# A change to a kernel

A Trainium2 kernel in raw Bass. Each change is traced through the code before it is run; then its result is given, and at the end why.

## The inputs

From the reference program:

~~~python
D_MODEL = 1024
BATCH = 1
SEQ = 256
DEPTH = 2
DEC_BATCH = 8
DEC_SEQ = 4
PAST_LEN = 2048
PAGE_SIZE = 128
N_BRANCH = 4
BRANCH_WIDTH = D_MODEL // N_BRANCH
EPS = 1e-6
GLA_HEADS = 4
GLA_HEAD_K = BRANCH_WIDTH // GLA_HEADS // 2
GLA_HEAD_V = BRANCH_WIDTH // GLA_HEADS
GLA_GATE_RANK = 16
GLA_GATE_TAU = 16.0
GLA_CHUNK = 32
MLA_HEADS = 4
MLA_NOPE_DIM = 64
MLA_ROPE_DIM = 32
MLA_V_DIM = BRANCH_WIDTH // MLA_HEADS
MLA_Q_LORA = 256
MLA_KV_LORA = 128
ROPE_THETA = 10000.0
Q_BLOCK = 128
RWKV_HEADS = 4
RWKV_HEAD = BRANCH_WIDTH // RWKV_HEADS
RWKV_DECAY_LORA = 64
RWKV_A_LORA = 64
RWKV_GATE_LORA = 128
RWKV_LN_EPS = 64e-5
MLSTM_HEADS = 4
MLSTM_HEAD_QK = BRANCH_WIDTH // MLSTM_HEADS
MLSTM_HEAD_V = BRANCH_WIDTH // MLSTM_HEADS
MLSTM_CHUNK = 64
MEM_LEN = 256
CA_HEADS = 4
CA_HEAD_DIM = D_MODEL // CA_HEADS
D_FF = 2816
CONV_W = 3
GLA_SIZES = (GLA_HEADS * GLA_HEAD_K, GLA_HEADS * GLA_HEAD_K, GLA_HEADS * GLA_HEAD_V, GLA_GATE_RANK, GLA_HEADS * GLA_HEAD_V)
~~~

The reference program's inputs, by name, type and shape:

~~~text
x_prompt: float32 [1, 256, 1024]
x_sample: float32 [8, 4, 1024]
mem_prompt: float32 [1, 256, 1024]
cache_ckv: float32 [2, 160, 128, 128]
cache_kpe: float32 [2, 160, 128, 32]
page_table: int32 [8, 16]
cache_mem_k: float32 [2, 8, 256, 4, 256]
cache_mem_v: float32 [2, 8, 256, 4, 256]
state_gla: float32 [2, 8, 4, 32, 64]
state_rwkv: float32 [2, 8, 4, 64, 64]
state_rwkv_shift: float32 [2, 8, 1024]
state_mlstm_c: float32 [2, 8, 4, 64, 64]
state_mlstm_n: float32 [2, 8, 4, 64]
state_mlstm_m: float32 [2, 8, 4]
state_conv: float32 [2, 8, 2, 2816]
norm_pre_mix: float32 [2, 1024]
norm_post_mix: float32 [2, 1024]
norm_pre_ca: float32 [2, 1024]
norm_post_ca: float32 [2, 1024]
norm_pre_ffn: float32 [2, 1024]
norm_post_ffn: float32 [2, 1024]
w_in: float32 [2, 1024, 7352]
gla_w_gate2: float32 [2, 16, 128]
gla_b_gate: float32 [2, 128]
gla_norm: float32 [2, 64]
mla_norm_q: float32 [2, 256]
mla_norm_kv: float32 [2, 128]
mla_w_uq: float32 [2, 256, 384]
mla_w_uk: float32 [2, 4, 128, 64]
mla_w_uv: float32 [2, 4, 128, 64]
rwkv_mu: float32 [2, 1024]
rwkv_w0: float32 [2, 256]
rwkv_w2: float32 [2, 64, 256]
rwkv_a0: float32 [2, 256]
rwkv_a2: float32 [2, 64, 256]
rwkv_g2: float32 [2, 128, 256]
rwkv_k_k: float32 [2, 256]
rwkv_k_a: float32 [2, 256]
rwkv_r_k: float32 [2, 4, 64]
rwkv_ln_w: float32 [2, 256]
rwkv_ln_b: float32 [2, 256]
mlstm_i_bias: float32 [2, 4]
mlstm_f_bias: float32 [2, 4]
mlstm_norm: float32 [2, 256]
w_branch: float32 [2, 4, 256, 1024]
w_out: float32 [2, 1024, 1024]
ca_norm_mem: float32 [2, 1024]
ca_w_q: float32 [2, 1024, 1024]
ca_w_k: float32 [2, 1024, 1024]
ca_w_v: float32 [2, 1024, 1024]
ca_w_o: float32 [2, 1024, 1024]
ffn_w_up: float32 [2, 1024, 5632]
ffn_conv_w: float32 [2, 3, 2816]
ffn_conv_b: float32 [2, 2816]
ffn_w_down: float32 [2, 2816, 1024]
~~~

## The kernel

This version passes the check below. Parts that the changes do not touch are left out, as marked.

~~~python
from contextlib import ExitStack
import numpy as np
import concourse.bass as bass
from concourse import mybir
F32 = mybir.dt.float32
I32 = mybir.dt.int32
ALU = mybir.AluOpType
ACT = mybir.ActivationFunctionType
AX = mybir.AxisListType
P = 128
D = 1024
KD = D // P
L = 2
TP, NB, TS = 256, 8, 4
NS = NB * TS
N = TP + NS
PAGES, PAGE = 16, 128
# ... lines 18 to 23 left out
CH = 64
NCH = TP // CH
TT = [(0, 128), (128, 128), (256, NS)]
EXT = 1 + TP + NB * (1 + TS)
# ... lines 28 to 30 left out
SCALE_MLA = 96.0 ** -0.5
SCALE_CA = 256.0 ** -0.5
GQ, GK, GR, CQ, CKV, MIX1, SPARE, MQ, MK, MO, RW = 0, 1, 2, 4, 6, 7, 8, 9, 11, 13, 15
# ... lines 34 to 55 left out
NCON = _v
# ... lines 57 to 63 stand in the diff
MIXING = [("gate", *MIX[0]), ("gate", *MIX[1])]
for _k, _dn in enumerate(MIX):
# ... lines 66 to 72 left out
IN_FIRST = len(IN_ORDER)
IN_ORDER += [j for j in range(NF) if j not in IN_ORDER and j != SPARE]
def plan():
    tiles, at = [], 0
    def add(stage, index, n, reader, hold=False):
        nonlocal at
        tiles.append((stage, index, at, n, reader))
        if not hold:
            at += n
# ... lines 82 to 107 left out
TILES, NBLOCK = plan()
# ... lines 109 to 120 left out
BANK = [bank_of(g) for g in range(len(TILES))]
PREV = [max((h for h in range(g) if BANK[h] == BANK[g]), default=None) for g in range(len(TILES))]
# ... lines 123 to 130 stand in the diff
def block_done(end):
    return max(g + 1 for g, t in enumerate(TILES) if t[2] < end)
def slot_done(s):
    return block_done((s + 1) * SLOT)
STAGES = {
# ... lines 136 to 160 left out
TIMES = {series: {"norm_squares": KD, "norm_applied": KD, "norm_gained": KD, "norm_early": KD - 1}.get(series, 1)
         for series in STAGES}
PLACE = {stage: k * TIMES[series] for series, stages in STAGES.items() for k, stage in enumerate(stages)}
EACH = {series: len(stages) * TIMES[series] for series, stages in STAGES.items()}
for _n, _names in (
        (1, "halo first_scaled ca_ot"),
        (5, "gate_made"),
        (2, "ca_max ca_o ca_oc ca_p ca_pn ca_pt ca_ptc ca_s conv_halo mla_max mla_ol mla_olc mla_p mla_pn mla_pt mla_ptc mla_s"),
        (3, "rw_bg rw_bgc rw_pair rw_pairm"),
        (4, "ca_max_s ca_p_s ca_pn_s ca_pt_s ca_pts ml_b ml_e ml_s ml_w mla_max_s mla_maxt mla_nm mla_ols mla_os mla_ot mla_p_s mla_pt_s "
# ... lines 171 to 183 stand in the diff
    EACH.update(dict.fromkeys(_names.split(), _n))
# ... lines 185 to 191 stand in the diff
            return ctx.enter_context(nc.sbuf_tensor(name, shape, dt))
        sems = {}
        def S(name):
            name = SERIES.get(name, name)
            if name not in sems:
                sems[name] = ctx.enter_context(nc.semaphore(name))
            return sems[name]
        now = [0]
        def at(name, n=1):
            return S(name), n + PLACE.get(name, 0) + now[0] * EACH[SERIES.get(name, name)]
        def before(name, n=1):
            return S(name), n + PLACE.get(name, 0) + (now[0] - 1) * EACH[SERIES.get(name, name)]
# ... lines 204 to 208 left out
        X = sb("x_residual", [P, KD, N])
        H = sb("h_normed", [P, KD, N])
        O = sb("o_branches", [P, KD, N])
        SQ = sb("squares", [P, KD, N])
        PR = sb("projected", [P, RW, N])
        RE = sb("rwkv_projected", [P, 8, EXT])
# ... lines 215 to 221 stand in the diff
        def carve(word, *shape):
            n = int(np.prod(shape))
            assert word + n <= WORK, (word, n)
            a = work[:, word:word + n]
            if len(shape) == 2:
                a = a.rearrange("p (a b) -> p a b", a=shape[0])
            elif len(shape) == 3:
                a = a.rearrange("p (a b c) -> p a b c", a=shape[0], b=shape[1])
            return a, word + n
        def C(name, n=None, rows=P, r0=0):
            n = {"ident": P, "ones": P}.get(name, 1) if n is None else n
            return con[r0:r0 + rows, CON[name]:CON[name] + n]
        def V(name, j=0, rows=P):
            return vec[0:rows, now[0], VEC[name] + j:VEC[name] + j + 1]
        def M(name, a, b, r0=0, r1=P):
# ... lines 237 to 259 stand in the diff
        g_cum, w0 = carve(w0, N)
        g_eb, w0 = carve(w0, N)
        g_enb, w0 = carve(w0, N)
        g_ebe, w0 = carve(w0, N)
        g_q, w0 = carve(w0, N)
        g_k, w0 = carve(w0, N)
# ... lines 266 to 272 stand in the diff
        g_s0, w0 = carve(w0, NB, 64)
        g_s1, _ = carve(g0, NB, 64)
        m_cqn, w0 = carve(g0, 2, N)
        m_qn, w0 = carve(w0, 2, N)
# ... lines 277 to 283 stand in the diff
        m_qp, w0 = carve(w0, N)
# ... lines 285 to 290 stand in the diff
        m_p = [sqf[:, i * 1024:(i + 1) * 1024].rearrange("p (h s) -> p h s", h=4) for i in range(2)]
        m_pt, _ = carve(g0, 2, 4, P)
        m_mx, m_nm, m_sum, m_rec = ([sqf[:, 2048 + 8 * k + 4 * i:2052 + 8 * k + 4 * i] for i in range(2)] for k in range(4))
        m_ps = sqf[:, 0:512]
        m_pts = sqf[:, 512:1024].rearrange("p (i r) -> p i r", i=4)
        m_own = sqf[:, 1024:1024 + P]
        m_po = sqf[:, 1152:1152 + NS]
        m_pot = sqf[0:NS, 1280:1280 + P]
        m_os = work[:, g0 + 2048:g0 + 2304]
        m_selr = sqf[:, 1408:1440]
        m_row = sqf[0:1, 1536:1536 + P]
# ... lines 302 to 309 stand in the diff
        l_nm = l_fe[:, 0:N]
        l_b = prf[:, 3 * EXT:3 * EXT + N]
        L_WE, L_EM, L_WI, L_SO = 0, N, 2 * N, 2 * N + NS
        l_rows = prf[:, 3 * EXT + N:3 * EXT + N + 2 * N + NS + NB]
        assert 3 * EXT + 3 * N + NS + NB <= MIX1 * N
        l_g, w0 = carve(m_end, N)
        l_mo, w0 = carve(w0, 1 + NB)
        l_m0, w0 = carve(w0, NB)
        assert L_WORK + 8500 <= m_end
        w0 = L_WORK
        l_gw, w0 = carve(w0, 24)
        l_kw, w0 = carve(w0, 3, 256)
        l_w, w0 = carve(w0, 4, 416)
        l_vb, w0 = carve(w0, 2, NB * 64)
        l_c0, w0 = carve(w0, 2, NB * 64)
        l_n0, w0 = carve(w0, 2, NB)
        l_nq, w0 = carve(w0, 2, NS)
        l_so, w0 = carve(w0, 2, NB)
        l_qw, w0 = carve(w0, 2, NS)
        l_den, w0 = carve(w0, 2, N)
        l_h, w0 = carve(w0, 2, N)
        l_r, w0 = carve(w0, 2, N)
        l_cp, w0 = carve(w0, 2, 64)
        l_np, l_end = carve(w0, 2)
        r_tw, w0 = carve(0, N)
        r_sg, w0 = carve(w0, N)
        r_s, w0 = carve(w0, 2, N)
        r_a, w0 = carve(w0, 2, N)
        r_g, w0 = carve(w0, 2, N)
        r_kk, w0 = carve(w0, 2, N)
        r_t, w0 = carve(w0, 2, N)
        r_cs, w0 = carve(w0, 2, N)
        r_csx, w0 = carve(w0, 2, N)
        r_cse, w0 = carve(w0, 2, N)
        r_rk, w0 = carve(w0, 2, N)
        r_al, w0 = carve(w0, 2, N)
        r_be, w0 = carve(w0, 2, N)
        r_ka, w0 = carve(w0, 2, N)
        r_rh, w0 = carve(w0, 2, N)
        r_bo, w0 = carve(w0, 2, N)
        r_d = work[:, w0 - 5 * 2 * N:w0 - 5 * 2 * N + 8 * (EXT - 1)].rearrange("p (a b) -> p a b", a=8)
        r_tok, w0 = carve(w0, 4, 256)
# ... lines 352 to 359 left out
        r_bv, w0 = carve(w0, 256)
        r_gt, w0 = carve(w0, 2, P)
        r_u, w0 = carve(w0, 256)
        r_st, w0 = carve(w0, 2, 64)
        r_s0, w0 = carve(w0, 2, NB * 64)
        r_uv = prf[:, 0:1024].rearrange("p (h n) -> p h n", h=2)
        r_tok2, w0 = carve(w0, 4, 256)
        r_bv2, w0 = carve(w0, 256)
        r_gt2, w0 = carve(w0, 2, P)
        assert l_end <= w0
        r_sh, w0 = carve(w0, 8, 1 + NB)
# ... lines 371 to 375 left out
        RW_BANKS = ((4, 5), (2, 3), (1, 2))
# ... lines 377 to 390 left out
        c_mem, w0 = carve(0, KD, MEM)
        c_mkt, w0 = carve(w0, KD, MEM)
        c_mv, w0 = carve(w0, 2, D)
# ... lines 394 to 401 left out
        c_pts, w0 = carve(w0, NB, 2, P)
        c_mx, w0 = carve(w0, 8)
        c_nm, w0 = carve(w0, 8)
        c_sum, w0 = carve(w0, 8)
        c_rec, w0 = carve(w0, 8)
        c_mx_s, w0 = carve(w0, NB)
        c_nm_s, w0 = carve(w0, NB)
        c_sum_s, w0 = carve(w0, NB)
        c_rec_s, w0 = carve(w0, NB)
        c_p = [sqf[:, i * 1024:(i + 1) * 1024].rearrange("p (h s) -> p h s", h=4) for i in range(2)]
        c_pt1, w0 = carve(w0, 2, 4, P)
# ... lines 413 to 415 left out
        f_f, w0 = carve(0, KF, N)
        f_a, w0 = carve(w0, 2, EXC)
        f_c, w0 = carve(w0, 2, EXC - 2)
        f_s, w0 = carve(w0, KF, 2 * NB)
        f_o, w0 = carve(w0, KF, 2 * (1 + NB))
# ... lines 421 to 432 left out
        def read_done(eng, stage):
            g = tiles_of(stage)[-1][0]
            eng.wait_ge(*at("bank_read_" + READER[g], READ_NO[g]))
        class Steps:
            def __init__(self, eng, chain):
                self.eng, self.chain, self.n = eng, chain, {}
            def __call__(self, ins, signal=None):
                name = SERIES.get(signal or self.chain, signal or self.chain)
                self.n[name] = self.n.get(name, 0) + 1
                own = self.n[name] - now[0] * EACH.get(name, 0)
# ... lines 443 to 445 left out
                self.eng.wait_ge(S(name), self.n[name])
        dq = {}
        def dma(eng, name, dst, src):
            dq[name] = dq.get(name, 0) + 16
            eng.dma_start(dst, src).then_inc(S(name), 16)
        def dram(layer, name, group=t_in):
            return group[name][layer]
        def cache(eng, layer, b):
# ... lines 454 to 461 stand in the diff
                for k in range(KD):
                    sp.dma_start(X[:, k, :], t_in["x"][:, k, :]).then_inc(S(f"load_x{k}"), 16)
                sp.dma_start(pages[:, :], t_in["pages"]).then_inc(S("load_pages"), 16)
                for layer in range(L):
                    now[0] = layer
                    def slot(s):
                        if s >= RING:
                            sp.wait_ge(*at("gemm_done", slot_done(s - RING)))
                        elif layer:
                            sp.wait_ge(*before("gemm_done", slot_done(next(r for r in range(NSLOT - RING, NSLOT) if r % RING == s))))
                        sp.dma_start(ring[:, s % RING, :], t_in["w"][layer, s, :, :]).then_inc(S(f"slot_full{s % RING}"), 16)
                    for s in range(N_IN):
                        if s or layer:
                            slot(s)
                        if s == RING - 1:
                            if layer == 0:
                                sp.dma_start(con[:, NCON1:], t_in["const"][:, NCON1:]).then_inc(S("load_con"), 16)
                                sp.wait_ge(S("load_pages"), 16)
# ... lines 480 to 489 stand in the diff
                            sp.wait_ge(*at("mla_pv", slot_after[s] + 1))
                        slot(s)
                for k in range(KD):
                    sp.wait_ge(*at("post_ffn_done", k + 1))
                    sp.dma_start(t_out["y"][:, k, :], X[:, k, :]).then_inc(S("store_y"), 16)
                sp.wait_ge(S("store_y"), 16 * KD)
            @block.gpsimd
            def _(pool):
                dma(pool, "load_shift", r_hs[:, :, :], dram(0, "shift"))
                added = 0
                for layer in range(L):
# ... lines 501 to 523 left out
                    dma(pool, "stores", dram(layer, "ckv", t_out), m_ck[:, :])
# ... lines 525 to 533 stand in the diff
                    dma(pool, "load_ml", l_c0[:, :, :], dram(layer, "ml_c"))
# ... lines 535 to 553 left out
                    for i in range(2 * NB):
# ... lines 555 to 557 left out
                        elif i >= MEM_SLOTS:
                            j = i - MEM_SLOTS
                            pool.wait_ge(*at("ca_ss_s", j + 1) if j < NB else at("ca_o_s", j - NB + 1))
                        src = t_in["mem_k" if i < NB else "mem_v"][layer, i % NB]
# ... lines 562 to 576 left out
            def _(pe):
                for layer in range(L):
                    now[0] = layer
                    mm = nc.tensor.matmul
                    def add(out, lhs, rhs):
                        return mm(out, lhs, rhs, start=False, stop=True, skip_group_check=True)
                    def put(out, lhs, rhs):
                        return mm(out, lhs, rhs, start=True, stop=True, skip_group_check=True)
                    def turn(out, in_):
                        k = in_.shape[0]
                        return nc.tensor.transpose(out, in_, ident[0:k, 0:k])
# ... lines 588 to 599 left out
                    def fill(blocks):
                        for i in range(filled[0], filled[0] + blocks):
                            (g, t), k = late[i // KD], i % KD
                            if k == 0:
                                bank_free(g)
                            slot_here(t[2] + k)
                            last = mm(ps[:, BANK[g], 0:N], block_of(t[2] + k), H[:, k, :], start=k == 0, stop=k == KD - 1)
                            if k == KD - 1:
                                last.then_inc(S("gemm_done"), 1)
                        filled[0] += blocks
# ... lines 610 to 634 left out
                    def mix(until):
                        for g, t, k in mixture[mixed[0]:until]:
                            d, n = t[1]
                            if k == 0:
                                bank_free(g)
                                if t[0] == "up" and d == 0 and n >= 2:
                                    pe.wait_ge(*at("ml_done" if n == 3 else "rw_done"))
                            slot_here(t[2] + k)
                            last = mm(ps[:, BANK[g], 0:N], block_of(t[2] + k), H[:, k, :] if t[0] == "gate" else O[:, 2 * n + k, :],
                                      start=k == 0, stop=k == t[3] - 1)
                            if k == t[3] - 1:
                                last.then_inc(S("gemm_done"), 1)
                        mixed[0] = until
# ... lines 648 to 676 left out
                            part(*tiles[-1], k).then_inc(S("gemm_done" if k == KD - 1 else norm + "_early"), 1)
# ... lines 678 to 688 left out
                    put(ps[0:4, 5, 0:N], C("ident", 8, 8)[:, F_AT:F_AT + 4], PR[0:8, MIX1, :]).then_inc(S("ml_f"), 1)
# ... lines 690 to 699 left out
                    last.then_inc(S("gemm_done"), 1)
# ... lines 701 to 737 left out
                    for b in range(NB):
                        j = TP + b * TS
                        for h, r, out in o_heads:
# ... lines 741 to 749 stand in the diff
                    last.then_inc(S("gla_ss"), 1)
                    fill(12)
# ... lines 752 to 766 left out
                    last.then_inc(S("mla_ql"), 1)
# ... lines 768 to 783 left out
                    for qt in range(2):
# ... lines 785 to 788 left out
                        last.then_inc(S("mla_pt"), 1)
# ... lines 790 to 795 left out
                        last.then_inc(S("mla_ol"), 1)
# ... lines 797 to 799 left out
                    for b in range(NB):
                        g, f = b // 2, b % 2
                        add(ps[0:NS, 2, NS * g:NS * g + NS], m_qz[:, g, 32 * f:32 * f + 32], m_ck[:, TP:N])
                    for b in range(NB):
# ... lines 804 to 825 stand in the diff
                        turn(ps[0:1, 2, 0:P], m_top[:, g:g + 1]).then_inc(S("mla_topt"), 1)
# ... lines 827 to 839 stand in the diff
                        for b in (2 * g, 2 * g + 1):
                            c = P + P * (b % 2)
# ... lines 842 to 848 stand in the diff
                    def outputs(g):
                        pe.wait_ge(*at("mla_os", g + 1))
# ... lines 851 to 886 stand in the diff
# ... lines 887 to 890 left out
                    pe.wait_ge(*at("ml_exp"))
# ... lines 892 to 908 left out
                    for hp in range(2):
                        if hp:
                            pe.wait_ge(*at("ml_em"))
                        for h in (2 * hp, 2 * hp + 1):
                            bias = ps[:, (4, 5, 1, 2)[h], :]
# ... lines 914 to 917 left out
                            add(bias[:, 256:416], sel, l_nm[0:4, P:N]).then_inc(S("ml_b"), 1)
# ... lines 919 to 1257 left out
            def _(act):
# ... lines 1259 to 1262 left out
                for layer in range(L):
# ... lines 1264 to 1266 left out
                    def copy(out, in_, signal=None):
                        step(A(out, in_, ACT.Copy), signal)
                    def wait(name, n=1):
                        act.wait_ge(*at(name, n))
# ... lines 1271 to 1276 left out
                    def squares(name, src, gained, sq=SQ, after=None, ks=range(KD)):
                        for k in ks:
                            if after:
                                wait(after, k + 1)
                            elif name == "pre_mix" and layer:
                                act.wait_ge(*before("post_ffn_done", k + 1))
# ... lines 1283 to 1290 left out
                    def into(stage, dst, name=None):
                        for g, t in tiles_of(stage):
# ... lines 1293 to 1295 left out
                            src = ps[:, BANK[g], 0:N]
# ... lines 1297 to 1307 left out
                    for g, t in tiles_of("in")[EARLY:]:
                        tile_ready(g)
                        j, src = t[1], ps[:, BANK[g], :]
# ... lines 1311 to 1315 left out
                    def late_out():
                        g, t = next(late)
                        tile_ready(g)
                        j, src = t[1], ps[:, BANK[g], :]
                        if j >= RW:
                            if j == RW:
                                wait("halo")
                            step(A(ext_prompt(RE[:, j - RW, :]), src[:, 0:TP], ACT.Copy))
                            copy(ext_sample(RE[:, j - RW, :]), per_batch(src[:, TP:N], TS), "bank_read_act")
                        else:
                            copy(PR[:, j, :], src[:, 0:N], "bank_read_act")
# ... lines 1327 to 1329 left out
                    for g, t in tiles_of("in_tok"):
# ... lines 1331 to 1338 left out
                        else:
                            for j in range(4):
# ... lines 1341 to 1347 stand in the diff
                    wait("gla_ss")
                    step(A(g_ra, ps[:, 2:4, 0:N], ACT.Ln, bias=eps, scale=1.0 / 64))
                    step(A(g_ra, g_ra, ACT.Exp, scale=-0.5), "gla_r")
                    wait("mla_ss")
                    step(A(m_rr[:, 0, :], ps[:, 4, 0:N], ACT.Ln, bias=eps, scale=1.0 / 256))
                    step(A(m_rr[:, 1, :], ps[:, 5, 0:N], ACT.Ln, bias=eps, scale=1.0 / 128))
# ... lines 1354 to 1359 stand in the diff
                        nk = (qt + 1) * P
                        wait("mla_max", qt + 1)
                        for h in range(4):
                            c = h % 2 * 256
                            step(A(m_p[qt][:, h, 0:nk], ps[:, 2 * qt + h // 2, c:c + nk], ACT.Exp, bias=m_nm[qt][:, h:h + 1],
                                   scale=SCALE_MLA, accum_out=m_sum[qt][:, h:h + 1]), "mla_p" if h == 3 else None)
                    late_out()
                    late_out()
                    for qt in range(2):
                        wait("mla_pt", qt + 1)
# ... lines 1370 to 1372 left out
                        wait("mla_ol", qt + 1)
                        copy(m_ol[:, :, qt * P:(qt + 1) * P], ps[:, qt, :].rearrange("p (h t) -> p h t", h=4), "mla_olc")
# ... lines 1375 to 1402 stand in the diff
                    def gates_made(*raw):
# ... lines 1404 to 1596 left out
            def _(dve):
                step = Steps(dve, "dve_step")
                for layer in range(L):
                    now[0] = layer
                    v = nc.vector
                    def wait(name, n=1):
                        dve.wait_ge(*at(name, n))
# ... lines 1604 to 1610 left out
                    def stt(out, a, s, b, op0, op1, signal=None):
                        step(v.scalar_tensor_tensor(out, a, s, b, op0, op1), signal)
                    def copy(out, in_, signal=None):
                        step(v.tensor_copy(out, in_), signal)
                    def fill(out, value, signal=None):
                        step(v.memset(out, value), signal)
                    MUL, ADD, SUB, MAX, MIN = ALU.mult, ALU.add, ALU.subtract, ALU.max, ALU.min
# ... lines 1618 to 1621 left out
                    def scaled_late(name, tiles):
                        wait(name + "_rstd")
                        for k in range(KD):
                            if k < KD - 1:
                                wait(name + "_early", k + 1)
                            else:
                                wait("gemm_done", tiles[-1][0] + 1)
# ... lines 1629 to 1642 left out
                    for g, t in in_tiles:
                        wait("gemm_done", g + 1)
# ... lines 1645 to 1649 left out
                    ts(g_t1, ps[:, 4, 0:N], V("gla_b"), None, ADD)
# ... lines 1651 to 1656 stand in the diff
                    tt(chunks(g_t2), bc(chunks(g_cum)[:, :, CH - 1:CH], [P, NCH, CH]), chunks(g_cum), SUB)
# ... lines 1658 to 1725 left out
                    for qt in range(2):
                        nk = (qt + 1) * P
                        wait("mla_p", qt + 1)
# ... lines 1729 to 1750 stand in the diff
                    ts(ext_sample(l_ie[0:4]), smp(PR[0:4, MIX1, :]), V("i_bias", 0, 4), None, ADD)
                    wait("load_m0", 16)
                    copy(per_batch(l_ie[0:4, 1 + TP:EXT], 1 + TS)[:, :, 0:1], l_m0[0:4, :].rearrange("p (b o) -> p b o", o=1))
                    wait("ml_log")
# ... lines 1755 to 1769 left out
                    tt(per_batch(rows[:, L_WE + TP:L_WE + N], TS), smp(l_g[0:4]), bc(nm_end, [4, NB, TS]), ADD)
# ... lines 1771 to 1779 stand in the diff
                        copy(m_row.rearrange("p (k q) -> p k q", k=4),
# ... lines 1781 to 1788 stand in the diff
                        copy(m_pot, ps[0:NS, 2, 2 * P:3 * P])
                        copy(m_pts, ps[:, 3, :].rearrange("p (i r) -> p i r", i=4), "mla_pts")
                        wait("mla_pv", 2 * g + 2)
                        step(v.reciprocal(m_recs, ps[:, 2, 384:385]))
                        ts(m_selr, C("sel_own", 32), m_recs, None, MUL)
                        copy(m_os, ps[:, 2, P:3 * P], "mla_os")
                        wait("mla_ot", g + 1)
# ... lines 1796 to 1803 stand in the diff
                    copy(l_gw[0:NS, 16:24], ps[0:NS, 0, 16:24], "ml_gw")
                    for i, (c0, n) in enumerate(TT):
# ... lines 1806 to 1825 left out
                    def up_out():
                        k, (g, t) = next(ups)
                        d, n = t[1]
                        wait("gemm_done", g + 1)
# ... lines 1830 to 2088 left out
    def put(name, a):
        c[:a.shape[0], CON[name]:CON[name] + a.shape[1]] = a
# ... lines 2091 to 2112 left out
    part, half, tok = row // 32, row // 16 % 2, row % TS
# ... lines 2114 to 2120 left out
        at = CON["sel_p"] + h // 2 * P + h % 2 * 64
# ... lines 2122 to 2148 left out
    kr = w[:, o_mla + 384:o_mla + 416]
# ... lines 2150 to 2154 left out
    parts = [feat[:IN_FIRST * KD], wide(tok), feat[IN_FIRST * KD:]]
# ... lines 2156 to 2169 left out
def kernel(**inputs):
# ... lines 2171 to 2188 left out
    for name, src in (("w0", "rwkv_w0"), ("a0", "rwkv_a0"), ("k_k", "rwkv_k_k"), ("k_a", "rwkv_k_a"), ("ln_w", "rwkv_ln_w"),
                      ("ln_b", "rwkv_ln_b"), ("ml_norm", "mlstm_norm"), ("norm_q", "mla_norm_q")):
# ... lines 2191 to 2211 left out
    mat("wa", i["rwkv_w2"])
# ... lines 2213 to 2219 stand in the diff
    a["mem_v"] = np.ascontiguousarray(mv.transpose(0, 1, 3, 2, 4)).reshape(L, NB, P, 2 * D)
    a["gla"] = np.ascontiguousarray(i["state_gla"].reshape(L, NB, P, 64).transpose(0, 2, 1, 3))
# ... lines 2222 to 2230 left out
    t_in = {k: nc.dram_tensor("in_" + k, t.shape, mybir.dt.from_np(t.dtype), kind="ExternalInput").ap()
# ... lines 2232 to 2243 left out
    mm = tok(o["ml_m_ps"])
# ... lines 2245 to 2255 left out
~~~

## The check

Each version is built for the chip and then run in the instruction-level simulator with its race detector on. The run must end, and the outputs must be finite and agree with the reference within bounds. A version can fail by a data race, a semaphore race, a deadlock, NaN or inf, wrong values, a read of memory that it has not written, or a refusal by the build. The simulator fills memory that was never written with NaN and refuses most reads of bytes that still belong to an earlier tile.

## Change 1, to the kernel above

~~~diff
--- before.py
+++ after.py
@@ -57,7 +57,8 @@
 NCON1 = CON["ident"]
 SLOT = 16
 RING = 5
-ROW = 160
+PAIR = 2 * P
+GROUP = 4 * PAIR
 GEMM_BANKS = 4
 EARLY = 3
 MIX = [(d, n) for n in (0, 1, 3, 2) for d in range(KD)]
@@ -123,8 +124,6 @@
 def tiles_of(*stages):
     return [(g, t) for g, t in enumerate(TILES) if t[0] in stages]
 N_IN = next(t[2] for t in TILES if t[0] == "gate") // SLOT
-KV_OWN = 4
-KV_LENT = (4, 5, 6)
 assert N_IN % RING == 3
 def gate_read(d, n):
     return READ_NO[next(g for g, t in tiles_of("gate") if t[1] == (d, n))]
@@ -171,13 +170,12 @@
             "mla_pts mla_top mla_topt rw_st"),
         (5, "rw_ds rw_u rw_uc"),
         (6, "rw_tok rw_tokc"),
-        (8, "ca_o_s ca_ss_s mixed mla_pv page_scores rotated_packed"),
+        (8, "ca_o_s ca_ss_s mixed mla_pv page_scores"),
         (12, "rows_free"),
         (11, "rw_off rw_t rw_x rw_xc rw_y"),
         (16, "load_conv load_gla load_m0 load_mat load_mem load_rw load_shift stores_conv"),
         (22, "conv conv_state gelu"),
         (32, "load_ml stores_mem"),
-        (40, "pages_copied pages_turned"),
         (48, "stores_rw"),
         (64, "stores"),
         (80, "stores_ml")):
@@ -185,7 +183,7 @@
 EACH.update({"gemm_done": len(TILES), "bank_read_act": READER.count("act"), "bank_read_dve": READER.count("dve")})
 EACH.update({f"slot_full{k}": 16 * len(range(k, NSLOT, RING)) for k in range(RING)})
 EACH.update({f"ca_full{k}": 16 * len(range(k, 2 * NB, MEM_SLOTS)) for k in range(MEM_SLOTS)})
-EACH.update({f"kv_full{b}": 16 * PAGES for b in range(NB)})
+EACH.update({f"kv_full{b}": 32 * PAGES for b in range(NB)})
 def program(nc, t_in, t_out):
     with ExitStack() as ctx:
         def sb(name, shape, dt=F32):
@@ -215,7 +213,7 @@
         VT = sb("values_by_token", [P, 3, 512])
         RS = sb("rstd", [P, N])[:, :]
         r_hs = sb("rwkv_last_rows", [P, 8, NB])
-        WORK = 17960
+        WORK = 18208
         L_WORK = 8640
         work = sb("work", [P, WORK])
         ps = ctx.enter_context(nc.psum_tensor("banks", [P, 8, 512], F32))
@@ -237,23 +235,22 @@
             return mat[r0:r1, MAT[name] + a:MAT[name] + b]
         ident = C("ident")
         eps, eps_r, one = C("eps"), C("eps_r"), C("one")
-        kv, w0 = [], 0
-        for i in range(KV_OWN):
-            a, w0 = carve(w0, PAGES, ROW)
-            kv.append([a])
         slots = ring[:, :, :].rearrange("p a b -> p (a b)")
-        def lend(word, n):
-            return slots[:, word:word + n * ROW].rearrange("p (g r) -> p g r", g=n)
-        kv.append([lend(4 * SLOT * P, 12), lend(3 * SLOT * P + KD * P, 4)])
-        kv.append([lend(0, PAGES)])
-        kv.append([lend(PAGES * ROW, PAGES)])
-        kv.append(kv[0])
-        def page_of(b, p):
-            part = 0 if p < kv[b][0].shape[1] else 1
-            return kv[b][part][:, p - part * kv[b][0].shape[1], :]
-        kv_after = {4: SLOT * (N_IN - 3), 5: SLOT * (N_IN - 1), 6: SLOT * (N_IN - 1) + KD}
-        slot_after = {N_IN: 4, N_IN + 1: 4, N_IN + 2: 5, N_IN + 3: 6, N_IN + 4: 6}
-        g0 = w0
+        sqf = SQ[:, :, :].rearrange("p a b -> p (a b)")
+        of = O[:, :, :].rearrange("p a b -> p (a b)")
+        def groups(tile, word):
+            return [tile[:, w:w + GROUP].rearrange("p (i k) -> p i k", i=4) for w in range(word, word + 4 * GROUP, GROUP)]
+        own = [groups(work, 4 * GROUP * k) for k in range(3)]
+        lent = [groups(slots, 3 * SLOT * P), groups(slots, 0)]
+        kv = own + lent[:1] + own + lent[1:]
+        kr = [of[:, 4 * N:4 * N + 512], of[:, 4 * N + 512:4 * N + 1024], work[:, 12 * GROUP:12 * GROUP + 512], sqf[:, 1792:2304]]
+        def latents(b, j):
+            return kv[b][j][:, :, 0:P]
+        def turned(b, j):
+            return kv[b][j][:, :, P:PAIR]
+        slot_after = {N_IN: 3, N_IN + 1: 3, N_IN + 2: 7, N_IN + 3: 7}
+        S_BANK = (4, 5, 0, 1)
+        g0 = 12 * GROUP + 512 - 2304
         g_t1, w0 = carve(g0, N)
         g_t2, w0 = carve(w0, N)
         g_t3, w0 = carve(w0, N)
@@ -266,7 +263,6 @@
         g_ke, w0 = carve(w0, N)
         g_ktok, w0 = carve(w0, 3, P)
         g_att, w0 = carve(w0, 3, 512)
-        sqf = SQ[:, :, :].rearrange("p a b -> p (a b)")
         g_vb = sqf[:, 0:4 * NB * 64].rearrange("p (h n) -> p h n", h=4)
         g_st, w0 = carve(w0, NCH + 1, 64)
         g_ra, w0 = carve(w0, 2, N)
@@ -277,7 +273,6 @@
         m_rr, w0 = carve(w0, 2, N)
         m_ta, w0 = carve(w0, N)
         m_tb, w0 = carve(w0, N)
-        m_kt, _ = carve(g0, 4, 512)
         m_ck, w0 = carve(w0, N)
         m_cktok, w0 = carve(w0, 3, P)
         m_kp, w0 = carve(w0, N)
@@ -285,6 +280,7 @@
         m_ql, w0 = carve(w0, 4, N)
         m_qz, w0 = carve(w0, NB // 2, 96)
         m_qpz, w0 = carve(w0, NB // 2, 288)
+        m_sq, _ = carve(w0, 3, N)
         m_ol, w0 = carve(w0, 4, N)
         m_top, w0 = carve(w0, NB // 2)
         m_otop, m_end = carve(w0, NB // 2)
@@ -302,8 +298,6 @@
         m_tops = sqf[0:1, 1664:1664 + NS]
         m_sums = sqf[:, 1700:1702]
         m_recs = sqf[:, 1702:1703]
-        m_krt = sqf[:, 1792:2304]
-        m_kr = [O[:, :, :].rearrange("p a b -> p (a b)")[:, 4 * N + i * 512:4 * N + (i + 1) * 512] for i in range(2)]
         prf = PR[:, :, :].rearrange("p a b -> p (a b)")
         l_x, l_t = O[:, 2, :], O[:, 3, :]
         l_fe, l_ie, l_me = (prf[:, k * EXT:(k + 1) * EXT] for k in range(3))
@@ -454,8 +448,11 @@
             at_b = [eng.value_load(pages[0:1, b * PAGES + p:b * PAGES + p + 1], min_val=0, max_val=POOL - 1)
                     for p in range(PAGES)]
             for p, page in enumerate(at_b):
+                i, j = p // 4, p % 4
                 src = t_in["pool"][layer, bass.ds(page, 1)].rearrange("g p a -> (g p) a")
-                eng.dma_start(page_of(b, p), src).then_inc(S(f"kv_full{b}"), 16)
+                eng.dma_start(kv[b][j][:, i, :], src).then_inc(S(f"kv_full{b}"), 16)
+                src = t_in["rotated"][layer, bass.ds(page, 1)].rearrange("g p a -> (g p) a")
+                eng.dma_start(kr[b % 4][32 * j:32 * j + 32, i * P:(i + 1) * P], src).then_inc(S(f"kv_full{b}"), 16)
         with nc.Block() as block:
             @block.sync
             def _(sp):
@@ -480,10 +477,11 @@
                             else:
                                 sp.wait_ge(*before("gemm_done", len(TILES)))
                                 sp.wait_ge(*before("stores_conv", 16))
-                        for b in {4: [0], 6: [1], 8: [2, 3]}.get(s, []):
+                                sp.wait_ge(*before("post_ffn_done", KD))
+                        for b in {4: [0], 7: [1]}.get(s, []):
                             cache(sp, layer, b)
-                    for b in (4, 6):
-                        sp.wait_ge(*at("gemm_done", block_done(kv_after[b])))
+                    for b, signal, n in ((2, "mla_ql", 1), (4, "mla_pv", 1), (6, "mla_pv", 3)):
+                        sp.wait_ge(*at(signal, n))
                         cache(sp, layer, b)
                     for s in range(N_IN, NSLOT):
                         if s in slot_after:
@@ -525,9 +523,13 @@
                     dma(pool, "stores", dram(layer, "kpe", t_out), m_kp[0:32, :])
                     if layer == 0:
                         pool.wait_ge(S("load_pages"), 16)
-                    pool.wait_ge(*at("gemm_done", block_done(kv_after[5])))
+                    pool.wait_ge(*at("gemm_done", block_done(SLOT * (N_IN - 3))))
+                    pool.wait_ge(*at("mla_pt", 2))
+                    cache(pool, layer, 3)
+                    pool.wait_ge(*at("mla_pv", 2))
                     cache(pool, layer, 5)
-                    pool.wait_ge(*at("mla_pv", 1))
+                    pool.wait_ge(*at("gemm_done", block_done(SLOT * (N_IN - 1))))
+                    pool.wait_ge(*at("page_scores", 4))
                     cache(pool, layer, 7)
                     pool.wait_ge(*at("mla_done"))
                     pool.wait_ge(*at("stores", 64))
@@ -741,9 +743,9 @@
                             last = add(out[:, j:j + TS], g_s0[r, b, :], g_q[r, j:j + TS])
                     last.then_inc(S("gla_o"), 1)
                     pe.wait_ge(*at("mla_sq"))
-                    mm(ps[:, 4, 0:N], C("ones"), O[:, 5, :], start=True, stop=False)
-                    mm(ps[:, 4, 0:N], C("ones"), O[:, 6, :], start=False, stop=True)
-                    put(ps[:, 5, 0:N], C("ones"), O[:, 7, :]).then_inc(S("mla_ss"), 1)
+                    mm(ps[:, 4, 0:N], C("ones"), m_sq[:, 0, :], start=True, stop=False)
+                    mm(ps[:, 4, 0:N], C("ones"), m_sq[:, 1, :], start=False, stop=True)
+                    put(ps[:, 5, 0:N], C("ones"), m_sq[:, 2, :]).then_inc(S("mla_ss"), 1)
                     pe.wait_ge(*at("gla_sq"))
                     for j in range(2):
                         last = put(ps[:, 2 + j, 0:N], C("blk64", P), SQ[:, j, :])
@@ -804,22 +806,16 @@
                         g, f = b // 2, b % 2
                         last = add(ps[0:NS, 2, NS * g:NS * g + NS], m_qpz[0:32, g, P * f:P * f + 32], m_kp[0:32, TP:N])
                     last.then_inc(S("mla_own"), 1)
-                    def turns(b, j):
-                        n = 5 * b + j
-                        if j == 0:
-                            pe.wait_ge(*at("rotated_packed", b + 1))
-                        if n >= 2:
-                            pe.wait_ge(*at("pages_copied", n - 1))
-                        for i in range(4):
-                            src = page_of(b, 4 * i + j - 1)[:, 0:P] if j else m_kr[b % 2][:, i * P:(i + 1) * P]
-                            last = turn(ps[:, 4 + n % 2, i * P:(i + 1) * P], src)
-                        last.then_inc(S("pages_turned"), 1)
                     def scores(b):
                         g, f = b // 2, b % 2
-                        pe.wait_ge(*at("pages_copied", 5 * b + 5))
-                        mm(ps[:, g % 2, :], m_qpz[:, g, P * f:P * f + P], m_krt, start=f == 0, stop=True, skip_group_check=True)
+                        bank = S_BANK[g]
+                        if b == 4:
+                            pe.wait_ge(*at("mla_olc", 2))
+                        pe.wait_ge(*at(f"kv_full{b}", 32 * PAGES))
+                        mm(ps[:, bank, :], m_qpz[:, g, P * f:P * f + P], kr[b % 4], start=f == 0, stop=True, skip_group_check=True)
                         for j in range(4):
-                            last = add(ps[32 * j:32 * j + 32, g % 2, :], m_qz[:, g, 32 * f:32 * f + 32], m_kt[:, j, :])
+                            last = add(ps[32 * j:32 * j + 32, bank, :].rearrange("p (i k) -> p i k", i=4),
+                                       m_qz[:, g, 32 * f:32 * f + 32], turned(b, j))
                         last.then_inc(S("page_scores"), 1)
                     def maxima(g):
                         pe.wait_ge(*at("mla_top", g + 1))
@@ -827,13 +823,12 @@
                     def maxima_back(g):
                         pe.wait_ge(*at("mla_max_s", g + 1))
                         turn(ps[:, 2, P:P + 1], m_row).then_inc(S("mla_maxt"), 1)
-                    def attend(g):
+                    def shares(g):
                         pe.wait_ge(*at("mla_p_s", g + 1))
                         for i in range(4):
                             turn(ps[:, 3, i * P:(i + 1) * P], m_ps[:, i * P:(i + 1) * P])
                         turn(ps[0:NS, 2, 2 * P:3 * P], m_po).then_inc(S("mla_pt_s"), 1)
-                        if g == NB // 2 - 1:
-                            mix(8)
+                    def values(g):
                         pe.wait_ge(*at("mla_pts", g + 1))
                         put(ps[:, 2, 384:385], C("sum_own", P), m_sums[:, 0:1])
                         add(ps[:, 2, 384:385], C("sum_own", P), m_sums[:, 1:2])
@@ -842,7 +837,7 @@
                             for i in range(4):
                                 for j in range(4):
                                     r = slice(32 * j, 32 * j + 32)
-                                    mm(ps[r, 2, c:c + P], m_pts[:, i, r], page_of(b, 4 * i + j)[:, 0:P],
+                                    mm(ps[r, 2, c:c + P], m_pts[:, i, r], latents(b, j)[:, i, :],
                                        start=i == 0 and b % 2 == 0, stop=True, skip_group_check=True)
                             last = add(ps[0:NS, 2, c:c + P], m_pot[:, 0:NS], m_cktok[0:NS, 2, :])
                             last.then_inc(S("mla_pv"), 1)
@@ -851,36 +846,53 @@
                         for f in range(2):
                             last = put(ps[:, 2, 16 * f:16 * f + 16], m_os[:, P * f:P * f + P], m_selr[:, 16 * f:16 * f + 16])
                         last.then_inc(S("mla_ot"), 1)
-                    turns(0, 0)
-                    turns(0, 1)
-                    for b in range(NB):
-                        g = b // 2 - 1
-                        turns(b, 2)
-                        if b % 2 == 0 and g >= 0:
-                            maxima(g)
-                        elif g >= 0:
-                            outputs(g)
-                        turns(b, 3)
-                        if b % 2 == 0 and g >= 0:
-                            maxima_back(g)
-                        turns(b, 4)
-                        fill(6 if b < 3 else 4 if b == 3 else 0)
-                        if b + 1 < NB:
-                            turns(b + 1, 0)
-                            turns(b + 1, 1)
-                        scores(b)
-                        fill(6 if b < 3 else 0)
-                        if b % 2 == 0 and g >= 0:
-                            attend(g)
-                    g = NB // 2 - 1
+                    scores(0)
+                    scores(1)
+                    fill(4)
+                    maxima(0)
+                    scores(2)
+                    maxima_back(0)
+                    scores(3)
+                    shares(0)
+                    fill(2)
+                    values(0)
+                    fill(4)
+                    outputs(0)
+                    fill(3)
+                    maxima(1)
+                    fill(2)
+                    maxima_back(1)
+                    fill(4)
+                    shares(1)
+                    fill(2)
+                    values(1)
+                    fill(4)
+                    outputs(1)
+                    fill(1)
+                    scores(4)
+                    fill(5)
+                    scores(5)
+                    fill(2)
+                    maxima(2)
+                    fill(3)
+                    maxima_back(2)
+                    scores(6)
+                    shares(2)
+                    fill(2)
+                    values(2)
+                    fill(2)
+                    outputs(2)
+                    scores(7)
                     mix(2)
-                    maxima(g)
+                    maxima(3)
                     mix(3)
-                    maxima_back(g)
+                    maxima_back(3)
                     mix(6)
-                    attend(g)
+                    shares(3)
+                    mix(8)
+                    values(3)
                     mix(10)
-                    outputs(g)
+                    outputs(3)
                     mix(11)
                     pe.wait_ge(*at("mla_ols", NB // 2))
                     for h in range(4):
@@ -1341,7 +1353,7 @@
                                 copy(VT[0:NS, 2, j * P:(j + 1) * P], ps[NS * j:NS * j + NS, BANK[g], 0:P],
                                      "bank_read_act" if j == 3 else None)
                     wait("bank_read_dve", EARLY)
-                    step(A(O[:, 5:8, :], PR[:, CQ:CQ + 3, :], ACT.Square), "mla_sq")
+                    step(A(m_sq, PR[:, CQ:CQ + 3, :], ACT.Square), "mla_sq")
                     late_out()
                     wait("gla_o")
                     step(A(SQ[:, 0:2, :], ps[:, 0:2, 0:N], ACT.Square), "gla_sq")
@@ -1354,6 +1366,9 @@
                     step(A(m_rr, m_rr, ACT.Exp, scale=-0.5), "mla_r")
                     for i in range(3):
                         late_out()
+                    wait("ml_abs")
+                    step(A(l_t[0:4, :], l_t[0:4, :], ACT.Exp))
+                    step(A(l_t[0:4, :], l_t[0:4, :], ACT.Ln, bias=one[0:4, :]), "ml_log")
                     wait("mla_ql")
                     copy(m_ql, ps[:, 0:4, 0:N], "mla_qlc")
                     for qt in range(2):
@@ -1375,28 +1390,20 @@
                         late_out()
                     def exps(g):
                         wait("mla_nm", g + 1)
-                        step(A(m_ps, ps[:, g % 2, :], ACT.Exp, bias=m_top[:, g:g + 1], scale=SCALE_MLA, accum_out=m_sums[:, 0:1]))
+                        step(A(m_ps, ps[:, S_BANK[g], :], ACT.Exp, bias=m_top[:, g:g + 1], scale=SCALE_MLA, accum_out=m_sums[:, 0:1]))
                         step(A(m_po, m_own[:, NS * g:NS * g + NS], ACT.Exp, bias=m_top[:, g:g + 1], scale=SCALE_MLA,
                                accum_out=m_sums[:, 1:2]), "mla_p_s")
                     late_out()
-                    wait("ml_abs")
-                    step(A(l_t[0:4, :], l_t[0:4, :], ACT.Exp))
-                    step(A(l_t[0:4, :], l_t[0:4, :], ACT.Ln, bias=one[0:4, :]), "ml_log")
-                    for b in range(NB):
-                        if b == 3:
-                            wait("ml_rows")
-                            step(A(l_rows[0:4, :], l_rows[0:4, :], ACT.Exp), "ml_exp")
-                        for j in range(5):
-                            n = 5 * b + j
-                            wait("pages_turned", n + 1)
-                            if b:
-                                wait("page_scores", b)
-                            copy(m_kt[:, j - 1, :] if j else m_krt, ps[:, 4 + n % 2, :], "pages_copied")
-                            if (b, j) in ((1, 1), (2, 1), (2, 3), (3, 1), (4, 1)):
-                                late_out()
-                        if b % 2 == 0 and b:
-                            exps(b // 2 - 1)
-                    exps(NB // 2 - 1)
+                    wait("ml_rows")
+                    step(A(l_rows[0:4, :], l_rows[0:4, :], ACT.Exp), "ml_exp")
+                    exps(0)
+                    late_out()
+                    exps(1)
+                    for i in range(3):
+                        late_out()
+                    exps(2)
+                    late_out()
+                    exps(3)
                     wait("mla_o")
                     copy(O[:, 2:4, :], ps[:, 0:2, 0:N], "mla_done")
                     gates = enumerate(tiles_of("gate"))
@@ -1651,6 +1658,7 @@
                     stt(g_t2, g_t1, -1.0, g_t1, MUL, MIN, "gla_abs")
                     wait("ml_f")
                     ts(l_x[0:4, :], ps[0:4, 5, 0:N], V("f_bias", 0, 4), None, ADD)
+                    stt(l_t[0:4, :], l_x[0:4, :], -1.0, l_x[0:4, :], MUL, MIN, "ml_abs")
                     wait("gla_log")
                     stt(g_t2, g_t1, 0.0, g_t3, MIN, SUB)
                     step(v.tensor_tensor_scan(g_cum, C("reset", N), g_t2, 0.0, MUL, ADD))
@@ -1729,22 +1737,6 @@
                         step(v.reciprocal(m_rec[qt], m_sum[qt]))
                         p = m_p[qt][:, :, 0:nk]
                         tt(p, p, m_rec[qt].rearrange("p (h o) -> p h o", o=1).broadcast_to([P, 4, nk]), MUL, "mla_pn")
-                    def pack_rotated(b):
-                        wait(f"kv_full{b}", 16 * PAGES)
-                        if b >= 2:
-                            wait("pages_turned", 5 * (b - 2) + 1)
-                        to, p0 = m_kr[b % 2].rearrange("p (g r) -> p g r", r=32), 0
-                        for part in kv[b]:
-                            p1 = p0 + part.shape[1]
-                            copy(to[:, p0:p1, :], part[:, :, P:ROW], "rotated_packed" if p1 == PAGES else None)
-                            p0 = p1
-                    pack_rotated(0)
-                    pack_rotated(1)
-                    stt(l_t[0:4, :], l_x[0:4, :], -1.0, l_x[0:4, :], MUL, MIN, "ml_abs")
-                    wait("mla_own")
-                    copy(m_own, ps[:, 2, 0:P])
-                    step(v.tensor_reduce(m_otop, ps[:, 2, 0:P].rearrange("p (g k) -> p g k", k=NS), AX.X, MAX), "mla_own_max")
-                    pack_rotated(2)
                     fill(l_fe[0:4, :], NEG)
                     fill(l_ie[0:4, :], 0.0)
                     ts(ext_prompt(l_ie[0:4]), PR[0:4, MIX1, 0:TP], V("i_bias", 0, 4), None, ADD)
@@ -1771,9 +1763,12 @@
                     copy(l_mo[0:4, 0:1], l_me[0:4, TP:TP + 1])
                     copy(l_mo[0:4, 1:1 + NB].rearrange("p (b o) -> p b o", o=1), ext_sample(l_me[0:4])[:, :, TS - 1:TS])
                     tt(rows[:, L_SO:L_SO + NB].rearrange("p (b o) -> p b o", o=1), m0, nm_end, ADD, "ml_rows")
+                    wait("mla_own")
+                    copy(m_own, ps[:, 2, 0:P])
+                    step(v.tensor_reduce(m_otop, ps[:, 2, 0:P].rearrange("p (g k) -> p g k", k=NS), AX.X, MAX), "mla_own_max")
                     for g in range(NB // 2):
                         wait("page_scores", 2 * g + 2)
-                        step(v.tensor_reduce(m_top[:, g:g + 1], ps[:, g % 2, :], AX.X, MAX))
+                        step(v.tensor_reduce(m_top[:, g:g + 1], ps[:, S_BANK[g], :], AX.X, MAX))
                         tt(m_top[:, g:g + 1], m_top[:, g:g + 1], m_otop[:, g:g + 1], MAX, "mla_top")
                         wait("mla_topt", g + 1)
                         step(v.tensor_reduce(m_tops, ps[0:1, 2, 0:P].rearrange("p (k q) -> p q k", k=4), AX.X, MAX))
@@ -1781,8 +1776,6 @@
                              m_tops.rearrange("p (o q) -> p o q", o=1).broadcast_to([1, 4, 32]), "mla_max_s")
                         wait("mla_maxt", g + 1)
                         ts(m_top[:, g:g + 1], ps[:, 2, P:P + 1], -SCALE_MLA, None, MUL, signal="mla_nm")
-                        if 2 * g + 3 < NB:
-                            pack_rotated(2 * g + 3)
                         wait("mla_pt_s", g + 1)
                         if g:
                             wait("mla_pv", 2 * g)
@@ -1796,8 +1789,6 @@
                         j = TP + 2 * TS * g
                         copy(m_ol[:, :, j:j + 2 * TS].rearrange("p h (f t) -> p h f t", f=2),
                              ps[:, 2, 0:32].rearrange("p (f h t) -> p h f t", f=2, h=4), "mla_ols")
-                        if 2 * g + 4 < NB:
-                            pack_rotated(2 * g + 4)
                     wait("mla_done")
                     wait("ml_turned")
                     copy(l_gw[:, 0:16], ps[:, 0, 0:16])
@@ -2213,7 +2204,8 @@
     mat("wa", i["rwkv_a2"], 64)
     mat("g2", i["rwkv_g2"])
     a["mat"] = m
-    a["pool"] = np.concatenate([i["cache_ckv"], i["cache_kpe"]], -1)
+    a["pool"] = np.concatenate([i["cache_ckv"], i["cache_ckv"].swapaxes(2, 3)], -1)
+    a["rotated"] = np.ascontiguousarray(i["cache_kpe"].swapaxes(2, 3))
     mk = i["cache_mem_k"].reshape(L, NB, MEM, KD, P)
     a["mem_k"] = np.ascontiguousarray(mk.transpose(0, 1, 4, 3, 2)).reshape(L, NB, P, 2 * D)
     mv = i["cache_mem_v"].reshape(L, NB, 2, P, D)
~~~

### Trace

1. Hunks in order.
- Constants: `ROW` goes; `PAIR`=256 and `GROUP`=1024 arrive. `KV_OWN`, `KV_LENT` go.
- `EACH`: `rotated_packed`, `pages_copied`, `pages_turned` go; `kv_full{b}` 256 -> 512 per layer.
- `WORK` 17960 -> 18208 words.
- Page buffers: `own`, `lent`, `kv`, `kr`, `S_BANK`; `g0` becomes `12 * GROUP + 512 - 2304`; `m_kt`, `m_krt`, `m_kr` go; `m_sq` is new.
- `cache`: two DMAs per page, into `kv[b][j]` and `kr[b % 4]`.
- SP: batches 0 and 1 at slots 4 and 7, batches 2, 4, 6 behind `mla_ql`, `mla_pv` 1, `mla_pv` 3. Pool: batches 3, 5, 7.
- PE: squares read `m_sq`; `turns` goes; scores read DMA'd pages in banks 4, 5, 0, 1; `attend` splits; new order of fills.
- ACT: `m_sq` write, `ml_log` earlier, page copies removed, late outputs regrouped.
- DVE: `ml_abs` earlier, packing removed, `mla_own` block later.
- Host: `pool` holds latents and their transpose; `rotated` is new.

2. Counts first. `cache` issues 16 pages times 2 DMAs times 16 = 512 per layer. `EACH` says `32 * PAGES` = 512, and `scores` waits `32 * PAGES`. That agrees in both layers. The full multiple is awaited with no intermediate value used, as the Trainium skill's DMA page requires.

3. Shapes. `kv[b][j][:, i, :]` is [128, 256], matching the concatenated pool page. `kr` rows 32j to 32j+31, columns 128i on, take a [32, 128] page. Score output on partitions 32j has 512 columns, one bank; `turned(b, j)` is [128, 4, 128]. `latents` yields 128 columns. Legal and initialised: all sixteen pages cover every row and column of `kr`.

4. Does PE still produce the fills? The old loop gives 12+12+12+4 = 40. The new one gives 4+2+4+3+2+4+2+4+1+5+2+3+2+2 = 40. ACT's five late outputs inside the old loop become 1+3+1 = 5. The totals match. The bank assignment and `bank_free` are left out, so a cycle is not shown here. `mix` still ends at 11 with the same sequence 2, 3, 6, 8, 10, 11.

5. `ml_abs` moves just after `l_x` is made, and ACT waits for it before the Exp and Ln. DVE waits for `ml_log` later. It has one increment each; closed.

6. Space of the page buffers in `work`. One batch is 4*1024 = 4096 words.
- `own[0]`: 0 to 4096. `own[1]`: 4096 to 8192. `own[2]`: 8192 to 12288.
- `kr[2]`: 12288 to 12800.
- `g0` = 12288 + 512 - 2304 = 10496.
So the last 2304 words of batch 2's region are also the start of the `g0` arena. From there: `m_cqn` 10496 to 11072, `m_qn` to 11648, `m_rr` to 12224, `m_ta` to 12512, `m_tb` to 12800. `m_ck` starts at 12800 (given `m_rr` follows `m_qn` directly, as the context shows). The overlay is deliberate, so its release must come after the last use of everything in 10496 to 12800 that is used before batch 2's pages.

7. What else is in that range? Two unchanged lines: `m_pt, _ = carve(g0, 2, 4, P)`, 1024 words, 10496 to 11520; and `m_os = work[:, g0 + 2048:g0 + 2304]`, 12544 to 12800. `m_pt` lies across `own[2][2]` (10240 to 11264) and `own[2][3]` (11264 to 12288). `m_os` is the second half of `kr[2]`.

8. Is batch 2 loaded only after `m_pt` is finished? SP does `sp.wait_ge(*at("mla_ql", 1)); cache(sp, layer, 2)`. The series `mla_ql` marks PE's query products. ACT then does `wait("mla_ql")`, `copy(m_ql, ...)`, and for each `qt` waits `mla_max`, makes `m_p`, waits `mla_pt` and goes on to `mla_ol`. The stage between `mla_pt` and `mla_ol` copies turned shares to SBUF (`mla_ptc`, body in left-out lines 1370 to 1372), and `m_pt` is the tile of that name and shape. Every such write comes after `mla_ql`, while SP's DMA may start at `mla_ql`. No wait of SP names `mla_ptc` or `mla_ol`. Pool's batch 3 does wait `mla_pt` 2, since `kr[3]` covers part of `m_p[1]`, but that does not hold SP.

9. Could the DMA's completion order it instead? PE's wait for `kv_full2` is in `scores(2)`, after the prompt work, so it orders the read of the pages, not the prompt's `m_pt` use. DMA into 10240 to 12288 is therefore unordered with ACT's writes and PE's reads of 10496 to 11520. The exact instructions are in left-out lines, so a fully printed case is worth following for `m_os`.

10. `m_os`, group 1. SP: `sp.wait_ge(*at("mla_pv", 3)); cache(sp, layer, 6)`; `kr[6 % 4]` is `kr[2]`, 12288 to 12800. `mla_pv` reaches 3 after batch 2's values. DVE then waits `mla_pv` 4 and does `copy(m_os, ps[:, 2, P:3 * P], "mla_os")` for g=1, writing 12544 to 12800. PE's `outputs(1)` reads `m_os` before `scores(4)`. What orders the batch 6 DMA against these? SP waits only for 3; DVE waits only for PE's 4; `kv_full6` is awaited by PE in `scores(6)`, later than `outputs(1)`. Nothing orders them. The columns i=2 and i=3 of `kr[2]` are exactly the overlapped words: DMA first leaves `scores(6)` with `m_os` in its keys, DVE first leaves `outputs(1)` with keys in its values.

11. The other reuses, briefly. `own[0]` for batch 4 waits `mla_pv` 1, its last reader in `values(0)`; `kr[0]` was read earlier in `scores(0)`. `own[1]` for batch 5 waits `mla_pv` 2. Batch 7 goes to `slots` from 0 behind block completion, with `kr[3]` released by `page_scores` 4. `m_sq` overlays `m_ol`, and the squares are consumed before `m_ol` is copied. `slot_after` reuses slots 3, 4 after batch 3's values (`mla_pv` 4), and slots 0, 1 after batch 7's (8). These hold.

12. Forecast: the conflict of batch 6's page DMA with `m_os` exists in both layers on every schedule, being a missing order, and batch 2's load over `m_pt` comes even earlier. With the race detector on, the run should stop there, before any output is compared. A build refusal or cycle is not shown by the printed lines. A data race is expected.

Verdict before the run: it fails with a data race (chance of passing: 6 in 100).

### Result

The version failed with a data race.

~~~text
RaceCondition: Single-core race (core 0)
WRITE(work) without proper synchronization with prior op WRITE(work) that updates kv_full2 to 208, but this WRITE only waited on kv_full2 >= 0. The prior op is SDMA packets on HWDGE queue of SP (qSPDynamicHW) engines 0,1,2,3,4,5,6,7,8,9,10,11,12,13,14,15 (#98 on engine 0).
Prior Instruction I-900 :  SP DMACopy out=[dt.float32@work_set+10496:[[18208, 128], [1, 256]], R64[SP_bcreg0_lo:SP_bcreg0_hi]] in=[dt.float32@in_pool_set:R[SP_tmp_898][[256, 128], [1, 256]], R64[SP_bcreg0_lo:SP_bcreg0_hi]] queue=qSPDynamicHW mode=Copy oob_is_err=True cce_op=AluOpType.bypass single_packet=False ant_dge_precooked=True  update:S[kv_full2]+=16
Current Instruction I-12611 : ACT Activation wait:S[mla_pt]>=1 out=[dt.float32@work_set+10496:[[18208, 128], [1, 512]]] in=[dt.float32@banks_set+2048:[[4096, 128], [1, 512]], 0, 1, 0] func=ActivationFunctionType.Copy  update:S[mla_ptc]++1
~~~

## Trying a fix

Steps 6 to 8 found it: `kv_full2` packets at word 10496, the `g0` of `m_pt`, meet the `mla_ptc` copy of I-12611, since `mla_ql` releases too early. Step 10's `m_os` slip is mended too: `mla_ol` 2 and `mla_ot` 2 follow the last reads.

~~~diff
--- before.py
+++ after.py
@@ -481,5 +481,5 @@
                         for b in {4: [0], 7: [1]}.get(s, []):
                             cache(sp, layer, b)
-                    for b, signal, n in ((2, "mla_ql", 1), (4, "mla_pv", 1), (6, "mla_pv", 3)):
+                    for b, signal, n in ((2, "mla_ol", 2), (4, "mla_pv", 1), (6, "mla_ot", 2)):
                         sp.wait_ge(*at(signal, n))
                         cache(sp, layer, b)
~~~

`mla_ol` 2 likely ends PE's reads of `m_pt`. `mla_ot` 2 ends the reads of `m_os` in `outputs(1)`, and through `mla_os` it also follows `mla_pv` 4, which frees batch 2's pages. Both signals precede `scores(2)` and `scores(6)` on PE and need no later load of SP, so no cycle appears. Counts and space are unchanged. The remaining risk is a second conflict in left-out lines that the first race hid. Chance of passing: 77 in 100.

The patched version passed the check.

The pass confirms that the reported race is gone and that no cycle appears; not run on a chip. It cures the fault, though whole batches now wait: `own[2][0]` and `own[2][1]` lie below `m_pt`, so `m_pt` gives their loads no reason to wait. The `mla_ot` wait was not tested alone; by the printed waits, moving `m_os` out of `kr[2]` would also mend that second place. The try has `mla_pv` 4 free batch 2's pages; `mla_pv` 3 already frees them. That `mla_ol` 2 ends the reads rested on left-out lines.

## Why change 1 failed

A load into reused words that another engine used last must wait for a signal that follows this last use. The overview page of the Trainium skill gives the ground: engines run in parallel and synchronize only through semaphores. Before the change `g0 = w0` was 4 * 16 * 160 = 10240, just past the `KV_OWN` buffers, so no page load touched the arena.

On a chip the values could come out wrong (not run): shares written after the page landed corrupt latents or keys, and a page landing before PE reads `m_pt` corrupts the shares.

The trace in hindsight. Steps 6 to 8 decided it. Step 8 inferred the writer from left-out lines, and the message confirms it. Step 7's list is incomplete: the unchanged lines of `g_t1` to `g_q`, `g_s1` and the later `l_` tiles also place tiles in 10496 to 12800. The patched version leaves them where they are and passes, so with its later waits they raise no report.

Step 10's second fault is supported by the printed waits, but no run reported it: the first run stopped earlier, and the patch mended both places at once. Step 4 left a cycle through `bank_free` open; the patched version ran to its end with the same order of fills, so there is none.

To carry over. When a scratch arena comes to overlap DMA destinations, because its base moved or because the buffers grew, list every tile that shares words with them, including those of unchanged lines, and check that each load and each such tile are ordered: whichever comes later must follow the last use of the other, read or write, and not just an earlier stage.
